# A change to a kernel

A Trainium2 kernel in raw Bass. Each change is traced through the code before it is run; then its result is given, and at the end why.

## The inputs

From the reference program:

~~~python
D_MODEL = 1024
BATCH = 1
SEQ = 256
DEPTH = 4
CHUNK = 64
Q_BLOCK = 128
N_MIXERS = 3
N_FOX = (DEPTH + 2) // 3
N_GLA = (DEPTH + 1) // 3
N_HGRN = DEPTH // 3
EPS = 1e-6
FOX_HEADS = 16
FOX_HEAD_DIM = D_MODEL // FOX_HEADS
FOX_IN = 4 * D_MODEL + FOX_HEADS
GLA_HEADS = 4
GLA_DK = D_MODEL // 2 // GLA_HEADS
GLA_DV = D_MODEL // GLA_HEADS
GLA_RANK = 16
GLA_TAU = 16.0
GLA_IN = 2 * GLA_HEADS * GLA_DK + 2 * D_MODEL + GLA_RANK
HGRN_EXPAND = 128
HGRN_HEADS = D_MODEL // HGRN_EXPAND
HGRN_DV = D_MODEL // HGRN_HEADS
HGRN_IN = 4 * D_MODEL
PEER_HEADS = 8
PEER_NKEYS = 128
PEER_EXPERTS = PEER_NKEYS * PEER_NKEYS
PEER_DQ = 256
PEER_TOPK = 16
PEER_TOKEN_BLOCK = 128
kernel_name = "hybrid_fox_gla_hgrn2_peer_trunk"
_drawn_inputs = setup_inputs
def setup_inputs(seed: int = 0) -> dict:
    key = jax.random.key(seed)
    ks = jax.random.split(key, 24)
    nrm = jax.random.normal
    D = D_MODEL
    f32 = jnp.float32
    return {
        "x": nrm(ks[0], (BATCH, SEQ, D), f32),
        "norm_mix": 1.0 + 0.05 * nrm(ks[1], (DEPTH, D), f32),
        "norm_ffn": 1.0 + 0.05 * nrm(ks[2], (DEPTH, D), f32),
        "fox_w_in": nrm(ks[3], (N_FOX, D, FOX_IN), f32) * D ** -0.5,
        "fox_b_f": 2.0 + 0.5 * nrm(ks[4], (N_FOX, FOX_HEADS), f32),
        "fox_q_gain": 1.0 + 0.05 * nrm(ks[5], (N_FOX, FOX_HEAD_DIM), f32),
        "fox_k_gain": 1.0 + 0.05 * nrm(ks[6], (N_FOX, FOX_HEAD_DIM), f32),
        "fox_w_out": nrm(ks[7], (N_FOX, D, D), f32) * D ** -0.5,
        "gla_w_in": nrm(ks[8], (N_GLA, D, GLA_IN), f32) * D ** -0.5,
        "gla_w_up": nrm(ks[9], (N_GLA, GLA_RANK, GLA_HEADS * GLA_DK), f32) * GLA_RANK ** -0.5,
        "gla_b_alpha": 0.1 * nrm(ks[10], (N_GLA, GLA_HEADS * GLA_DK), f32),
        "gla_out_gain": 1.0 + 0.05 * nrm(ks[11], (N_GLA, GLA_HEADS, GLA_DV), f32),
        "gla_w_out": nrm(ks[12], (N_GLA, D, D), f32) * D ** -0.5,
        "hgrn_w_in": nrm(ks[13], (N_HGRN, D, HGRN_IN), f32) * D ** -0.5,
        "hgrn_lb_logits": 0.5 * nrm(ks[14], (DEPTH, D), f32),
        "hgrn_out_gain": 1.0 + 0.05 * nrm(ks[15], (N_HGRN, HGRN_HEADS, HGRN_DV), f32),
        "hgrn_w_out": nrm(ks[16], (N_HGRN, D, D), f32) * D ** -0.5,
        "peer_w_q": nrm(ks[17], (DEPTH, D, PEER_HEADS * PEER_DQ), f32) * D ** -0.5,
        "peer_sub_keys": nrm(ks[18], (DEPTH, PEER_HEADS, 2, PEER_NKEYS, PEER_DQ // 2), f32) * (PEER_DQ // 2) ** -0.5,
        "peer_u": nrm(ks[19], (DEPTH, PEER_EXPERTS, D), f32) * D ** -0.5,
        "peer_v": nrm(ks[20], (DEPTH, PEER_EXPERTS, D), f32) * (PEER_HEADS * PEER_TOPK) ** -0.5,
    }
def setup_inputs(seed=0):
    import zlib
    import numpy as np
    out = dict(_drawn_inputs(seed))
    spreads = {}
    factors = {'fox_k_gain': 2.739}
    for name, (base, spread) in spreads.items():
        noise = np.random.default_rng([zlib.crc32(name.encode()), seed]).standard_normal(out[name].shape)
        drawn = base * np.exp(spread * noise) if base else spread * noise
        out[name] = __import__('jax').numpy.asarray(drawn.astype(out[name].dtype))
    for name, factor in factors.items():
        out[name] = (out[name] * factor).astype(out[name].dtype)
    return out
~~~

## The kernel

This version passes the check below. Parts that the changes do not touch are left out, as marked.

~~~python
from contextlib import ExitStack
import numpy as np
import concourse.bass as bass
from concourse import mybir
ALU = mybir.AluOpType
ACT = mybir.ActivationFunctionType
F32 = mybir.dt.float32
F32R = mybir.dt.float32r
U32 = mybir.dt.uint32
BF16 = mybir.dt.bfloat16
F16 = mybir.dt.float16
AX = mybir.AxisListType
P = 128
D = 1024
SEQ = 256
TT = SEQ // P
DC = D // P
# ... lines 18 to 23 left out
PH, NK, TOPK = 8, 128, 16
GATE_SCALE = 2.0 ** 14
NCH = NK
HALF = NCH // 2
# ... lines 28 to 31 left out
RAW, HI, LO = 4, 4, 2
# ... lines 33 to 37 left out
V_BANKS = (0, 2, 1, 3)
# ... lines 39 to 45 left out
QUERY_BANKS = (4, 5, 7)
SUMMED = 2 * PH - 2
KIND = ["fox", "gla", "hgrn", "fox"]
GROUPS = {"fox": 4, "gla": 3, "hgrn": 4}
# ... lines 50 to 56 left out
class Plan:
    def __init__(self):
        self.layers = []
        n = ev = tq = gu = fox = pw = 0
        for l, kind in enumerate(KIND):
# ... lines 62 to 71 left out
            n += NCH
            L["v"] = n
            n += NCH
# ... lines 75 to 79 left out
            else:
                L["masks"] = [(L["out"] + 1 + tt) % HI for tt in range(TT)]
                L["banks"] = CORE_BANKS[kind]
# ... lines 83 to 87 left out
GATE_AT = (GROUPS["fox"] - 1) * DC
PIECES = 2 * DC
PRM = {}
# ... lines 91 to 119 left out
def build(nc, stream, x, prm_d, wup_d, sk_d, out):
    N = PLAN.slabs
    with ExitStack() as ctx:
# ... lines 123 to 127 left out
        xx = sb("xx", [P, DC, 2, SEQ], F32R)
        xhi, xlo = xx[:, :, 0, :], xx[:, :, 1, :]
        big = sb("big", [P, NCH * SEQ])
        raw = sb("raw", [P, RAW, D])
        hi = sb("hi", [P, HI, D], F32R)
        lo = sb("lo", [P, LO, D], F32R)
# ... lines 134 to 151 left out
        ps = ctx.enter_context(nc.psum_tensor("ps", [P, 8, 512], F32))
        s_raw = [sem(f"s_raw{i}") for i in range(RAW)]
        s_hi, s_lo, s_used = sem("s_hi"), sem("s_lo"), sem("s_used")
# ... lines 155 to 178 left out
        s_xfree = sem("s_xfree")
        s_uc, s_uh = sem("s_uc"), sem("s_uh")
        s_whi, s_wlo = sem("s_whi"), sem("s_wlo")
# ... lines 182 to 252 left out
        def log_gate(L, h, tt=None):
            return xx[:, h] if tt is None else xx[:, h, :, tt * P:(tt + 1) * P]
        def early_heads(L):
            return HEADS[L["kind"]] * len(EARLY) // DC
        def chunk(j):
            return H[:, j, :] if isinstance(j, int) else H[:, bass.ds(j, 1), :].rearrange("p c t -> p (c t)")
        @block.sync
        def _(sp):
# ... lines 261 to 264 left out
            def load(n, s):
                sp.wait_ge(s_lo, n - RAW + 1)
                sp.dma_start(raw[:, s, :], stream[bass.ds(n, 1)].rearrange("o p c -> p (o c)")
                             if not isinstance(n, int) else stream[n]).then_inc(s_raw[s], 16)
# ... lines 269 to 279 left out
            def load_half_columns(n0):
                for j in range(DC):
                    n, nh, c = n0 + j, j // 4, 2 * (j % 4)
                    sp.wait_ge(s_lo, n - RAW + 1)
                    sp.dma_start(raw[:, n % RAW, :].rearrange("p (c w) -> p c w", c=2),
                                 stream[n0 + c:n0 + c + 2, :, nh * 512:(nh + 1) * 512].rearrange("c p w -> p c w")
                                 ).then_inc(s_raw[n % RAW], 16)
            def load_values_last(n0):
                for j in range(2 * DC):
                    n = n0 + j
                    sp.wait_ge(s_lo, n - RAW + 1)
                    sp.dma_start(raw[:, n % RAW, :], stream[n0 + (j + DC) % (2 * DC)]).then_inc(s_raw[n % RAW], 16)
            at = RAW
            for L in PLAN.layers:
                if L["kind"] == "fox":
                    n0 = L["in"] + GATE_AT
                    load_run(at, n0)
                    load_half_columns(n0)
                    at = n0 + DC
                else:
                    n0 = L["in"] + (GROUPS[L["kind"]] - 2) * DC
                    load_run(at, n0)
                    load_values_last(n0)
                    at = n0 + 2 * DC
            load_run(at, N)
            for i in range(4):
                tt, w = i % 2, slice(i // 2 * 512, (i // 2 + 1) * 512)
# ... lines 307 to 310 left out
        def _(pool):
# ... lines 312 to 318 left out
            nc.gpsimd.affine_select(out=ident[:], in_=ident[:], compare_op=ALU.not_equal, fill=1.0,
                                    base=0, pattern=[[-1, P]], channel_multiplier=1).then_inc(s_const, 1)
# ... lines 321 to 325 left out
            link(nc.gpsimd.affine_select(out=BIG0[:, 0:P], in_=BIG0[:, 0:P], compare_op=ALU.is_ge, fill=0.0,
                                         base=0, pattern=[[1, P]], channel_multiplier=-1))
            link(nc.gpsimd.tensor_copy(nur[:], BIG0[:, 0:P]))
            link(nc.gpsimd.iota(BIG0[:, P:P + 2 * TOPK], pattern=[[1, TOPK], [0, 2]], base=0, channel_multiplier=0,
                                allow_small_or_imprecise_dtypes=True))
            link(nc.gpsimd.tensor_copy(iap[:].rearrange("p a b -> p (a b)"), BIG0[:, P:P + 2 * TOPK]))
            link(nc.gpsimd.iota(BIG0[:, 0:P], pattern=[[1, P]], base=0, channel_multiplier=0,
# ... lines 333 to 335 left out
            link(nc.gpsimd.affine_select(out=maskb[:], in_=maskb[:], compare_op=ALU.is_ge, fill=NEG,
                                         base=0, pattern=[[-1, P]], channel_multiplier=1))
            nc.gpsimd.memset(sm[:, 59:60], 0.0).then_inc(s_const, 1)
            def keep(ap, pattern, base, cm):
                link(nc.gpsimd.affine_select(out=ap, in_=ap, compare_op=ALU.is_ge, fill=0.0,
                                             base=base, pattern=pattern, channel_multiplier=cm))
            norms = [0]
            def norm_power(out_, in_):
                norms[0] += 1
                pool.wait_ge(s_ss, norms[0])
                nc.gpsimd.tensor_tensor(out_, in_, minus_half.broadcast_to([P, in_.shape[1]]), ALU.pow).then_inc(s_sq, 1)
            def split_first(n0):
                for n in (n0, n0 + 1):
                    if n:
                        pool.wait_ge(s_lo, n)
                    pool.wait_ge(s_hi, n + 1)
                    if n >= LO:
                        pool.wait_ge(s_used, n - LO + 1)
                    nc.gpsimd.tensor_tensor(lo[:, n % LO, :], raw[:, n % RAW, :], hi[:, n % HI, :],
                                            ALU.subtract).then_inc(s_lo, 1)
# ... lines 356 to 365 left out
            def linear_constants():
# ... lines 367 to 387 left out
                link(nc.gpsimd.affine_select(out=MK[:, 7, :], in_=MK[:, 7, :], compare_op=ALU.not_equal,
                                             fill=1.0, base=0, pattern=[[-1, P]], channel_multiplier=1))
            for L in PLAN.layers:
# ... lines 391 to 393 left out
                if l:
                    pool.wait_ge(s_wlo, NCH * l)
# ... lines 396 to 410 left out
                else:
                    for tt in range(TT):
                        pool.wait_ge(s_used, L["out"] - 2 + tt)
                        nc.gpsimd.tensor_copy(hi[:, L["masks"][tt], :].rearrange("p (l t) -> p l t", t=P),
# ... lines 415 to 421 left out
        def _(act):
# ... lines 423 to 427 left out
            def round_slab(n, base):
                k = base % RAW
                act.wait_ge(s_raw[k], landed(n, base))
                if not (isinstance(n, int) and n < HI):
                    act.wait_ge(s_used, n - HI + 1)
                nc.scalar.copy(hi[:, base % HI, :], raw[:, k, :]).then_inc(s_hi, 1)
            def landed(n, base):
                return 16 * (n // RAW + 1) if isinstance(n, int) else (n + (RAW - base % RAW)) * (16 // RAW)
            def transposed(tau, gain, chunks=range(DC)):
                for c in chunks:
                    act.wait_ge(s_tp, DC * tau + (c | 1) + 1)
                    nc.scalar.activation(xhi[:, c, :], ps[:, c // 2, (c % 2) * SEQ:(c % 2 + 1) * SEQ], ACT.Copy,
                                         scale=1.0 if gain is None else prm[:, gain + c:gain + c + 1]
# ... lines 441 to 447 left out
            def evacuate(L, g):
# ... lines 449 to 456 left out
                for tt in (1, 0) if L["kind"] == "fox" and g == 2 else (0, 1):
                    for nh in range(2):
                        nc.scalar.activation(PR[:, tt, g * D + nh * 512:g * D + (nh + 1) * 512],
                                             ps[:, BANKS[g % 2] + 2 * tt + nh, :], fn,
                                             scale=MIX_SCALE[:, tt:tt + 1]).then_inc(s_ev, 1)
            def project_in(L):
                G = GROUPS[L["kind"]]
# ... lines 464 to 484 left out
            def evacuate_values(L, tt):
                g = GROUPS[L["kind"]] - 1
                act.wait_ge(s_used, L["in"] + DC * (g + 1))
                for nh in range(2):
                    nc.scalar.activation(PR[:, tt, g * D + nh * 512:g * D + (nh + 1) * 512],
                                         ps[:, BANKS[g % 2] + 2 * tt + nh, :], ACT.Copy,
# ... lines 491 to 575 left out
            def linear(L):
                kind, H_ = L["kind"], HEADS[L["kind"]]
                dv = D // H_
                banks = L["banks"]
                U = 2 * H_
                for u in range(U + 2):
                    if u == U + 1:
                        transposed(3 * L["l"] + 1, PRM[kind + "_gain"], EARLY)
                    if u < U:
# ... lines 585 to 588 left out
                        nc.scalar.activation(EB[:, u % 2].rearrange("p l t -> p (l t)"),
                                             ps[:, banks["decays"]:banks["decays"] + 2, :].rearrange("p b c -> p (b c)"),
# ... lines 591 to 597 left out
                    if u >= 2 and u % 2 == 0:
                        h = u // 2 - 1
                        act.wait_ge(s_gs, L["gu"] + u)
                        nc.scalar.copy(CS[:, h % 2, :], ps[:, banks["cross"], (h % 2) * P:(h % 2 + 1) * P]).then_inc(s_gc, 1)
                    if u >= 2:
# ... lines 603 to 605 left out
                        o = ps[:, banks["values"], (w % 2) * 256:(w % 2) * 256 + dv]
# ... lines 607 to 610 left out
            for L in PLAN.layers:
# ... lines 612 to 647 left out
                n0 = L["u"]
                for q in range(4):
                    act.wait_ge(s_xt, DC * l + 2 * q + 2)
                    nc.scalar.copy(xhi[:, 2 * q:2 * q + 2, :], XT[:, 2 * q:2 * q + 2, :]).then_inc(s_nhi, 1)
# ... lines 652 to 655 left out
                def u_steps(j0, j1):
                    with act.Fori(j0 // 4, j1 // 4) as i:
                        for s in range(4):
                            round_slab(i * 4 + (n0 + s + 2), n0 + s + 2)
# ... lines 660 to 665 left out
                for j in range(EXP_AT - 4, EXP_AT):
                    round_slab(n0 + j + 2, n0 + j + 2)
                    if j == EXP_AT - 1:
                        round_slab(n0 + j + 3, n0 + j + 3)
                    if j % 2:
                        u_pair(j // 4, j % 4)
                round_slab(n0 + EXP_AT + 3, n0 + EXP_AT + 3)
# ... lines 673 to 676 left out
                for j in range(EXP_AT, HALF):
                    if j >= EXP_AT + 2:
                        round_slab(n0 + j + 2, n0 + j + 2)
# ... lines 680 to 682 left out
                def sum_of(b):
                    return H[:, NCH - 4 + 2 * b:NCH - 2 + 2 * b, :]
# ... lines 685 to 687 left out
                def gelu_sums(i, b):
                    act.wait_ge(s_uh, i * 2 + (HALF // 2 * (l - 1) + b + 1))
                    nc.scalar.activation(H[:, bass.ds(i * 4 + 2 * b, 2), :].rearrange("p c t -> p (c t)"),
                                         sum_of(b).rearrange("p c t -> p (c t)"), ACT.Gelu).then_inc(s_cev, 1)
                def sum_step(i, s, first=False):
                    round_slab(i * 4 + (n0 + s + 2), n0 + s + 2)
# ... lines 694 to 702 left out
                with act.Fori(HALF // 4 + 1, NCH // 4 - 1) as i:
                    for s in range(4):
                        sum_step(i, s)
                for s in range(3):
                    sum_step(NCH // 4 - 1, s)
                round_slab(L["v"] + 1, L["v"] + 1)
                n0 = L["v"]
                def round_w(j, s, wait=True):
                    if wait:
                        act.wait_ge(s_used, j + (n0 - 3))
                    nc.scalar.copy(xhi[:, s, :], chunk(j)).then_inc(s_whi, 1)
                for half in range(2):
                    j0 = half * HALF
                    act.wait_ge(s_hm, GL * l + 2 + (half + 1) * GB)
                    for s in range(2):
                        if half == 0:
                            act.wait_ge(s_xfree, 2 * l + s + 1)
                        round_w(j0 + s, s, wait=half == 1)
                    if half == 0:
                        gelu_sums(NCH // 4 - 1, 0)
                        corrections(NCH // 4 - 1, 1)
                    def v_step(i, s, k):
                        n = k + (n0 + j0 + 2)
                        if not isinstance(i, int) or n < N:
                            round_slab(n, n0 + s + 2)
                        if not isinstance(i, int) or i == 0 or s < 2:
                            round_w(k + (j0 + 2), (s + 2) % 4, wait=not (isinstance(i, int) and half == 0 and k < 2))
                        if half == 0 and isinstance(i, int) and i == 0 and s == 0:
                            gelu_sums(NCH // 4 - 1, 1)
                    steps(act, HALF, v_step, first=True)
        @block.vector
        def _(dve):
# ... lines 735 to 743 left out
            def split_slab(n, base):
                dve.wait_ge(s_hi, n + 1)
                if not (isinstance(n, int) and n < LO):
                    dve.wait_ge(s_used, n - LO + 1)
                nc.vector.tensor_tensor(lo[:, base % LO, :], raw[:, base % RAW, :], hi[:, base % HI, :],
                                        ALU.subtract).then_inc(s_lo, 1)
            def transposed(tau, gain, chunks=range(DC)):
                for c in chunks:
                    dve.wait_ge(s_xhi, DC * tau + (c | 1) + 1)
                    nc.vector.scalar_tensor_tensor(
                        out=xlo[:, c, :], in0=ps[:, c // 2, (c % 2) * SEQ:(c % 2 + 1) * SEQ],
                        scalar=1.0 if gain is None else prm[:, gain + c:gain + c + 1], in1=xhi[:, c, :],
                        op0=ALU.mult, op1=ALU.subtract).then_inc(s_xlo, 1)
            def mean_squares(out_, in_, n):
                nc.vector.tensor_scalar(out_, in_, 1.0 / n, EPS, ALU.mult, ALU.add).then_inc(s_ss, 1)
                ab["sq"] += 1
                return ab["sq"]
            def residual(r, n, banks):
                for i in range(4):
                    nh, tt = divmod(i, 2)
# ... lines 764 to 767 left out
                    w = resid[:, tt, nh * 512:(nh + 1) * 512]
                    nc.vector.tensor_tensor(w, ps[:, banks[2 * tt + nh], :], w, ALU.add).then_inc(s_res, 1)
# ... lines 770 to 779 left out
            def scale_rows(stage, bank):
                dve.wait_ge(s_rr, ab["rr"])
                link(nc.vector.tensor_copy(RB[stage], ps[:, bank, 0:SEQ]))
# ... lines 783 to 791 left out
            def scaled_low(l, q):
                dve.wait_ge(s_nhi, 4 * l + q + 1)
                w = slice(2 * q, 2 * q + 2)
                nc.vector.tensor_tensor(xlo[:, w, :], XT[:, w, :], xhi[:, w, :], ALU.subtract).then_inc(s_nlo, 1)
# ... lines 796 to 854 left out
            def fox_core(L):
# ... lines 856 to 864 left out
                sig = lambda half: PR[:, :, 3 * D + half * 512:3 * D + (half + 1) * 512]
                def gate_out_of_psum(half):
                    dve.wait_ge(s_used, gate_slab + 4 * (half + 1))
                    for tt in range(TT):
                        nc.vector.tensor_scalar(sig(half)[:, tt, :], ps[:, 6 + tt, :], MIX_SCALE[:, tt:tt + 1],
                                                -87.0 if half == 0 else None, ALU.mult,
                                                *((ALU.max,) if half == 0 else ())).then_inc(s_fg, 1)
# ... lines 872 to 996 left out
            def linear_core(L):
                kind, H_ = L["kind"], HEADS[L["kind"]]
                dv = D // H_
                banks = L["banks"]
# ... lines 1001 to 1015 left out
                for u in range(U + 1):
# ... lines 1017 to 1042 left out
                    if u >= 1:
# ... lines 1044 to 1046 left out
                        half = ps[:, banks["scores"][w % 2]:banks["scores"][w % 2] + 2, :].rearrange("p b (l t) -> p b l t", t=P)
# ... lines 1048 to 1053 left out
                        nc.vector.copy_predicated(slots, picked[:, 0:4, :], half[:, 0]).then_inc(s_gm, 1)
                        dve.wait_ge(s_gs, g + 1)
                        dve.wait_ge(s_gm, g + 1)
                        ins = nc.vector.copy_predicated(slots, picked[:, 4:8, :], half[:, 1])
# ... lines 1058 to 1061 left out
                gain, tau = PRM[kind + "_gain"], 3 * L["l"] + 1
                transposed(tau, gain, EARLY[:2])
                dve.wait_ge(s_go, L["gu"] + U)
                late = mean_squares(sm[:, 24 + UA:24 + U], sm[:, 8 + UA:8 + U], dv)
                transposed(tau, gain, EARLY[2:])
# ... lines 1067 to 1070 left out
                transposed(tau, gain, LATE)
# ... lines 1072 to 1168 left out
            def split_w(k, n, s):
                dve.wait_ge(s_whi, n)
                nc.vector.tensor_tensor(xlo[:, s, :], chunk(k), xhi[:, s, :], ALU.subtract).then_inc(s_wlo, 1)
            def pairs(v, n):
# ... lines 1173 to 1175 left out
            def key_one_hots(i, half, at):
                dve.wait_ge(s_g, i + (at + 2))
                nc.vector.tensor_tensor(ohg[:, 1].rearrange("p t (a b) -> p t a b", b=2),
                                        pairs(iota16[:, half * HALF:(half + 1) * HALF], HALF),
                                        of_tokens(e2p, i, HALF), ALU.is_equal).then_inc(s_eq, 1)
            def row_one_hots(i):
                nc.vector.tensor_tensor(oh1[:].rearrange("p t (a b) -> p t a b", b=2), pairs(iota16[:], P),
# ... lines 1183 to 1189 left out
            def weigh(i, half, at):
                dve.wait_ge(s_g, i + (at + 3))
                v = H[:, half * HALF:(half + 1) * HALF, bass.ds(i * TB, TB)]
# ... lines 1193 to 1201 left out
            for L in PLAN.layers:
# ... lines 1203 to 1213 left out
                dve.wait_ge(s_lo, L["small"] + 2)
# ... lines 1215 to 1251 left out
                dve.wait_ge(s_lo, L["wq"] + 2)
# ... lines 1253 to 1264 left out
                        scaled_chunk(l, 2 * k - 13)
                fed, owed = [L["u"]], [0]
                def feed():
                    split_slab(fed[0], fed[0])
                    fed[0] += 1
                def spend(ns):
                    owed[0] += ns
                    while owed[0] >= ROUTE_SHARE and fed[0] <= L["u"] + HALF:
                        owed[0] -= ROUTE_SHARE
                        feed()
                feed()
                for q in range(4):
                    scaled_low(l, q)
                feed()
                for tt in range(TT):
                    route(L, tt, spend)
                while fed[0] < L["u"] + EXP_AT + 2:
                    feed()
                for tt in range(TT):
                    gate(L, tt)
                while fed[0] < L["u"] + PICKS_AT + 2:
                    feed()
                g0 = GL * l
                dve.wait_ge(s_g, g0 + 2)
                gT = ps[:, 7, 0:SEQ].unsqueeze(2).broadcast_to([P, SEQ, 2])
                link(nc.vector.tensor_scalar(gatep[:, 0], gT, GATE_SCALE, None, ALU.mult))
                mark(nc.vector.tensor_copy(e2p[:], ps[:, 6, SEQ:2 * SEQ].unsqueeze(2).broadcast_to([P, SEQ, 2])))
                nc.vector.tensor_copy(e1p[:], ps[:, 6, 0:SEQ].unsqueeze(2).broadcast_to([P, SEQ, 2])).then_inc(s_hm, 1)
                nc.vector.scalar_tensor_tensor(out=gatep[:, 1], in0=gT, scalar=GATE_SCALE, in1=gatep[:, 0],
                                               op0=ALU.mult, op1=ALU.subtract).then_inc(s_hm, 1)
                dve.wait_ge(s_hm, g0 + 2)
                key_one_hots(0, 0, g0)
                feed()
                row_one_hots(0)
                gated(0, 2 * GB * l)
                while fed[0] <= L["u"] + HALF:
                    feed()
                for half in range(2):
                    n0 = (L["u"] + HALF, L["v"])[half]
                    at, eq = g0 + half * GB, 2 * GB * l + half * GB
                    if half == 1:
                        split_w(0, NCH * l + 1, 0)
                    def sums(n, b):
                        dve.wait_ge(s_uc, n)
                        w = H[:, NCH - 4 + b:NCH - 2 + b, :]
                        nc.vector.tensor_tensor(w, ps[:, U_BANKS[b]:U_BANKS[b] + 2, 0:SEQ], w, ALU.add).then_inc(s_uh, 1)
                    def g_step(i, s, k):
                        first, last = isinstance(k, int) and k < 4, isinstance(k, int) and k >= HALF - 4
                        following = (0, 1, at + GB, eq + GB) if last else (i + 1, half, at, eq)
                        more = not (half == 1 and last)
                        split_slab(k + (n0 + 1), n0 + s + 1)
                        if half == 0 and (s == 2 or s == 0 and not first):
                            sums(i * 2 + (HALF // 2 * l + s // 2), 2 - s)
                        if half == 1 and first and s == 0:
                            sums(HALF // 2 * (l + 1), 2)
                        if half == 1 and not (isinstance(k, int) and k == HALF - 1):
                            split_w(k + 1, k + (NCH * l + 2), (s + 1) % 4)
                        if s == 1:
                            if first:
                                dve.wait_ge(s_cev, (1 + HALF) * l + 1 + HALF // 2 * (half + 1))
                            weigh(i, half, at)
                        if more and s == 1:
                            key_one_hots(*following[:3])
                        if more and s == 2:
                            row_one_hots(following[0])
                        if more and s == 3:
                            gated(following[0], following[3])
                    steps(dve, HALF, g_step, first=True)
                n0 = L["v"] + HALF
                dve.wait_ge(s_wlo, NCH * l + HALF)
                split_w(HALF, NCH * l + HALF + 1, 0)
                def v_step(i, s, k):
                    if not (isinstance(k, int) and k == HALF - 1):
                        split_slab(k + (n0 + 1), n0 + s + 1)
                        split_w(k + (HALF + 1), k + (NCH * l + HALF + 2), (s + 1) % 4)
                steps(dve, HALF, v_step)
                residual(2 * l + 2, L["end"], V_BANKS)
        @block.tensor
        def _(pe):
            def product(out_, lh, ll, rh, rl, start, stop):
# ... lines 1345 to 1386 stand in the diff
                ins.then_inc(s_used, 1)
            def last_step(n, c, banks, r=None):
                pe.wait_ge(s_lo, n + 1)
                for i in range(4):
                    nh, tt = divmod(i, 2)
                    t, w = slice(tt * P, (tt + 1) * P), slice(nh * 512, (nh + 1) * 512)
                    ins = product(ps[:, banks[2 * tt + nh], :], xhi[:, c, t], xlo[:, c, t],
                                  hi[:, n % HI, w], lo[:, n % LO, w], False, True)
                    ins.then_inc(s_fin if i < 3 else s_used, 1)
                for q in range(4) if r is not None else ():
                    for tt in range(TT):
                        resid_transposed(r, tt, (2 * q, 2 * q + 1), 2 if q < 2 else 3 if (q, tt) == (2, 0) else 4)
            def resid_transposed(r, tt, chunks, added):
                pe.wait_ge(s_res, 4 * r + added)
                for c in chunks:
                    ins = tile_transposed(c, tt, resid[:, tt, :])
                    if tt == 1:
                        ins.then_inc(s_tp, 1)
            def scale_spread(stage, bank):
                for tt in range(TT):
                    ins = nc.tensor.matmul(ps[:, bank, tt * P:(tt + 1) * P], ones[:].broadcast_to([P, P]),
                                           DG[stage][:, tt, :], start=True, stop=True)
                ins.then_inc(s_rr, 1)
            def tile_transposed(c, tt, rows):
                o = (c % 2) * SEQ + tt * P
                return nc.tensor.transpose(ps[:, c // 2, o:o + P], rows[:, c * P:(c + 1) * P], ident[:])
            def transposed(chunks, src):
                for c in chunks:
                    for tt in range(TT):
                        ins = tile_transposed(c, tt, src(tt))
                    ins.then_inc(s_tp, 1)
            def project_in(L):
                kind, tau = L["kind"], 3 * L["l"]
                for n in range(L["small"], L["in"]):
                    pe.wait_ge(s_xlo, DC * tau + 2)
                    col_step(n, n, ps[:, 0, 0:SEQ], tau)
                for g in range(GROUPS[kind] - (kind == "fox")):
                    if kind == "fox" and g == 2:
                        pe.wait_ge(s_ct, L["fox"] + 1)
                    if g == 1:
                        pe.wait_ge(s_xlo, DC * (tau + 1))
                        if kind == "hgrn":
                            pe.wait_ge(s_lbc, 2)
                        else:
                            pe.wait_ge(s_da, HANDED[L["l"]][0] + 1)
                    if g >= 2:
                        pe.wait_ge(s_ev, L["ev"] + 4 * (g - 1))
                    if g == 2 and kind != "fox":
                        pe.wait_ge(s_tqd, L["tq"] + HEADS[kind] // 2)
                        if kind == "gla":
                            pe.wait_ge(s_tqa, L["tq"] + HEADS[kind] // 2)
                    for c in range(DC):
                        n = L["in"] + g * DC + c
                        row_step(n, n, c, BANKS[g % 2], c == 0, c == DC - 1, tau if g == 0 else None)
                        if kind != "hgrn" and n == L["in"] + 2:
                            pe.wait_ge(s_dg, 2 * L["l"] + 1 - (L["l"] > 2))
                            scale_spread("mix", 1)
                        if kind == "fox":
                            fox_early(L, n - L["in"])
                        else:
                            linear_early(L, n - L["in"])
                        if kind == "hgrn" and n == L["in"]:
                            pe.wait_ge(s_lb, 1)
                            pe.wait_ge(s_xlo, DC * tau + 4)
                            for q in range(DC):
                                ins = nc.tensor.matmul(ps[:, q // 4, (q % 4) * P:(q % 4 + 1) * P],
                                                       lbs[:, q:q + 1].broadcast_to([P, P]), ident[:],
                                                       start=True, stop=True)
                            ins.then_inc(s_lbr, 1)
                        if kind == "gla" and n == L["in"] + 4:
                            pe.wait_ge(s_wup, 16)
                            pe.wait_ge(s_low, 2)
                            pe.wait_ge(s_xlo, DC * (tau + 1))
                            for tt in range(TT):
                                ins = nc.tensor.matmul(ps[:, 2 + tt, :], LOWT[0:GLA_RANK + 1, tt * P:(tt + 1) * P],
                                                       WUP[0:GLA_RANK + 1, :], start=True, stop=True)
                            ins.then_inc(s_z, 1)
            def chunks_transposed(L, banks, at=0):
                for b in banks:
                    for c in (2 * b, 2 * b + 1):
# ... lines 1467 to 1489 left out
            def fox(L):
# ... lines 1491 to 1497 left out
                def gate_piece(p):
                    j, q = divmod(p, 2)
                    n, half, c = gate_slab + j, j // 4, 2 * (j % 4) + q
                    if q == 0:
                        pe.wait_ge(s_lo, n + 1)
                    w = slice(q * 512, (q + 1) * 512)
                    for tt in range(TT):
                        t = slice(tt * P, (tt + 1) * P)
# ... lines 1506 to 1509 left out
                        ins = product(ps[:, 6 + tt, :], xhi[:, c, t], xlo[:, c, t],
                                      hi[:, n % HI, w], lo[:, n % LO, w], c == 0, c == DC - 1)
# ... lines 1512 to 1563 left out
            def fox_out(L):
                f, tau = L["fox"], 3 * L["l"] + 1
                gates = 4 * f + 3, 4 * f + 4
                heads = FOX_HEADS * (f + 1)
                free = (s_fg, gates[0]), (s_fg, gates[1]), (s_o, heads - 1), (s_o, heads)
                for c in range(DC - 1):
# ... lines 1570 to 1572 left out
                    row_step(L["out"] + c, L["out"] + c, c, None, c == 0, False, tau, FOX_BANKS, free if c == 0 else ())
                pe.wait_ge(s_xlo, DC * (tau + 1))
                last_step(L["out"] + DC - 1, DC - 1, FOX_BANKS, 2 * L["l"] + 1)
            def linear_out(L):
                units = L["gu"] + 2 * HEADS[L["kind"]]
                free = {"gla": ((s_gr, units), (s_gr, units), (s_gc, units // 2), (s_go, units)),
                        "hgrn": ((s_gx, units), (s_gx, units), (s_gr, units), (s_gr, units))}[L["kind"]]
                for c in range(DC - 1):
# ... lines 1581 to 1583 left out
                    row_step(L["out"] + c, L["out"] + c, c, BANKS[0], c == 0, False, 3 * L["l"] + 1, None,
                             free if c == 0 else ())
# ... lines 1586 to 1600 left out
            def decays(L, u):
# ... lines 1602 to 1608 left out
                for part in range(2):
                    for b in range(2):
                        ins = nc.tensor.matmul(ps[:, L["banks"]["decays"] + b, :], log_gate(L, h, tt)[:, part, :],
                                               hi[:, L["masks"][tt], b * 512:(b + 1) * 512],
                                               start=part == 0, stop=part == 1)
                ins.then_inc(s_gd, 1)
            def linear(L):
                kind, H_ = L["kind"], HEADS[L["kind"]]
                dv = D // H_
                G, banks = GROUPS[kind], L["banks"]
                vg = (G - 1) * D
                U = 2 * H_
                def scores(u):
# ... lines 1622 to 1628 left out
                    b = banks["scores"][u % 2]
                    if tt == 1:
                        nc.tensor.matmul(ps[:, banks["cross"], (h % 2) * P:(h % 2 + 1) * P], KS[:, h % 2, :],
# ... lines 1632 to 1637 left out
                    t = slice(tt * P, (tt + 1) * P)
                    nc.tensor.matmul(ps[:, b + 1, 3 * P:4 * P], TR[:, H_ + h, t], TR[:, h, t],
                                     start=True, stop=True).then_inc(s_gs, 1)
                def values(u):
# ... lines 1642 to 1647 left out
                    o = ps[:, banks["values"], (u % 2) * 256:(u % 2) * 256 + dv]
# ... lines 1649 to 1668 left out
            def key_scores(L, tt, queries=None):
                for b in range(4):
                    for q in range(4):
                        c = 4 * b + q
                        if queries is not None and c % 2 == 0:
                            if c < SUMMED:
                                pe.wait_ge(s_qs, SUMMED * queries + c + 2)
                            else:
                                pe.wait_ge(s_cev, (1 + HALF) * queries + 1)
                        ins = nc.tensor.matmul(ps[:, b, q * NK:(q + 1) * NK], QT[:, c, tt * P:(tt + 1) * P],
                                               SK[:, c * NK:(c + 1) * NK], start=True, stop=True)
                    ins.then_inc(s_sc, 1)
            def g_product(i, oh, at):
                pe.wait_ge(s_ohg, i + (oh + 1))
                pe.wait_ge(s_hm, i + (at + 2))
                for t in range(TB):
                    o = ps[:, 6 + t // 8, t % 8 * HALF:(t % 8 + 1) * HALF]
                    for q in range(2):
                        ins = nc.tensor.matmul(o, oh1[:, t, :], ohg[:, q, t, :], start=q == 0, stop=q == 1)
                ins.then_inc(s_g, 1)
            pe.wait_ge(s_const, 1)
            resid_transposed(0, 0, range(DC), 2)
            resid_transposed(0, 1, range(DC), 4)
            for L in PLAN.layers:
                l, kind = L["l"], L["kind"]
                project_in(L)
                if kind == "fox":
                    fox(L)
                    fox_out(L)
                else:
                    linear(L)
                    linear_out(L)
                c0 = (1 + HALF) * l + 1
                for c in range(2 * PH):
                    if 3 <= c <= SUMMED:
                        pe.wait_ge(s_qs, SUMMED * l + c - 2)
                    n, bank = L["wq"] + c, QUERY_BANKS[min(c, SUMMED) % 3]
                    if c < SUMMED:
                        sum_col_step(n, n, bank, tau=3 * l + 2 if c == 0 else None)
                    else:
                        col_step(n, n, ps[:, bank, (c % 2) * SEQ:(c % 2 + 1) * SEQ])
                    if c == 4:
                        pe.wait_ge(s_dg, 2 * l + 2 - (l > 1))
                        scale_spread("ffn", 6)
                pe.wait_ge(s_sk, 16 * (l + 1))
                key_scores(L, 0, l)
                n0 = L["u"]
                def u_steps(j0, j1):
                    with pe.Fori(j0 // 4, j1 // 4) as i:
                        for s in range(4):
                            if s % 2 == 0:
                                pe.wait_ge(s_cev, i * 2 + (c0 + s // 2 - 1))
                            col_step(i * 4 + (n0 + s), n0 + s, ps[:, 4 + s // 2, (s % 2) * SEQ:(s % 2 + 1) * SEQ])
                def sum_step(i, s, first=False, last=False):
                    if s == 2 and first:
                        pe.wait_ge(s_cev, c0 + HALF // 2)
                    if s % 2 == 0 and not first:
                        pe.wait_ge(s_uh, i * 2 + (HALF // 2 * (l - 1) + s // 2 - 1))
                    sum_col_step(i * 4 + (n0 + s), n0 + s, U_BANKS[s], (0, 1) if last and s == 3 else ())
                    if s == 0:
                        g_product(i, 2 * GB * l - GB, GL * l - GB)
                for j in range(4):
                    if j == 2:
                        pe.wait_ge(s_cev, c0)
                    col_step(n0 + j, n0 + j, ps[:, 4 + j // 2, (j % 2) * SEQ:(j % 2 + 1) * SEQ],
                             pairs=4 * l if j == 0 else None)
                u_steps(4, SCORES_AT)
                pe.wait_ge(s_rt, 3 * (TT * l + 1))
                key_scores(L, 1)
                u_steps(SCORES_AT, PICKS_AT)
                pe.wait_ge(s_route, TT * (l + 1))
                for w in range(3):
                    for tt in range(TT):
                        o = (w % 2) * SEQ + tt * P
                        ins = nc.tensor.transpose(ps[:, 6 + w // 2, o:o + P], ROUT[tt][:, w, :], ident[:])
                    if w:
                        ins.then_inc(s_g, 1)
                u_steps(PICKS_AT, HALF)
                for s in range(4):
                    sum_step(HALF // 4, s, first=True)
                with pe.Fori(HALF // 4 + 1, NCH // 4 - 1) as i:
                    for s in range(4):
                        sum_step(i, s)
                for s in range(4):
# ... lines 1753 to 1764 stand in the diff
def slabs_of_rows(w):
    n = w.shape[1] // D
    return w.reshape(DC, P, n, D).transpose(2, 0, 1, 3).reshape(n * DC, P, D)
def slabs_of_columns(w):
    n = w.shape[1] // P
    return w.reshape(DC, P, n, P).transpose(2, 1, 0, 3).reshape(n, P, D)
def narrow_slab(w):
    return slabs_of_columns(np.concatenate([w, np.zeros((D, P - w.shape[1]), w.dtype)], axis=1))
def kernel(x, norm_mix, norm_ffn, fox_w_in, fox_b_f, fox_q_gain, fox_k_gain, fox_w_out,
           gla_w_in, gla_w_up, gla_b_alpha, gla_out_gain, gla_w_out,
           hgrn_w_in, hgrn_lb_logits, hgrn_out_gain, hgrn_w_out,
           peer_w_q, peer_sub_keys, peer_u, peer_v):
    import concourse.bacc as bacc
    from concourse.bass_utils import run_bass_kernel_spmd
    stream = np.empty((PLAN.slabs, P, D), np.float32)
    def put(n, slabs):
        stream[n:n + len(slabs)] = slabs
    w_in = {"fox": fox_w_in, "gla": gla_w_in, "hgrn": hgrn_w_in}
    w_out = {"fox": fox_w_out, "gla": gla_w_out, "hgrn": hgrn_w_out}
    for L in PLAN.layers:
        l, kind = L["l"], L["kind"]
        which = L["fox"] if kind == "fox" else 0
        wi, wo = np.asarray(w_in[kind][which]), np.asarray(w_out[kind][which])
        wide = GROUPS[kind] * D
        if SMALL[kind]:
            put(L["small"], narrow_slab(wi[:, wide:]))
        put(L["in"], slabs_of_rows(wi[:, :wide]))
        put(L["out"], slabs_of_rows(wo))
        put(L["wq"], slabs_of_columns(np.asarray(peer_w_q[l])))
        u = np.asarray(peer_u[l]).reshape(P, NCH, DC, P)
        put(L["u"], u.transpose(1, 3, 2, 0).reshape(NCH, P, D))
        put(L["v"], np.asarray(peer_v[l]).reshape(P, NCH, D).transpose(1, 0, 2))
    def columns(a):
        return np.asarray(a).reshape(-1, DC, P).transpose(2, 0, 1).reshape(P, -1)
    prm = np.zeros((P, NPRM), np.float32)
    for name, a in (("mix", norm_mix), ("ffn", norm_ffn), ("gla_gain", gla_out_gain), ("hgrn_gain", hgrn_out_gain),
                    ("lb", hgrn_lb_logits)):
        c = columns(a)
        prm[:, PRM[name]:PRM[name] + c.shape[1]] = c
    for name, a in (("qg", fox_q_gain), ("kg", fox_k_gain)):
        a = np.asarray(a)
        prm[:, PRM[name]:PRM[name] + 2] = np.concatenate([a, a], axis=1).T
    prm[0:FOX_HEADS, PRM["bf"]:PRM["bf"] + 2] = np.asarray(fox_b_f).T
    wup = np.concatenate([np.asarray(gla_w_up[0]), np.asarray(gla_b_alpha)], axis=0)
    sk = np.asarray(peer_sub_keys).transpose(0, 4, 1, 2, 3).reshape(DEPTH, P, 2 * PH * NK)
    nc = bacc.Bacc("TRN2", target_bir_lowering=False, num_devices=1)
    arrays = {"stream": stream, "x": np.asarray(x).reshape(SEQ, D), "prm": prm, "wup": wup, "sk": sk}
    aps = {k: nc.dram_tensor(f"in_{k}", a.shape, F32, kind="ExternalInput").ap() for k, a in arrays.items()}
    out = nc.dram_tensor("out_0", (SEQ, D), F32, kind="ExternalOutput").ap()
    build(nc, aps["stream"], aps["x"], aps["prm"], aps["wup"], aps["sk"], out)
    r = run_bass_kernel_spmd(nc, [{f"in_{k}": np.ascontiguousarray(a) for k, a in arrays.items()}], core_ids=[0])
    return r.results[0]["out_0"].reshape(1, SEQ, D)
~~~

## The check

Each version is built for the chip and then run in the instruction-level simulator with its race detector on. The run must end, and the outputs must be finite and agree with the reference within bounds. A version can fail by a data race, a semaphore race, a deadlock, NaN or inf, wrong values, a read of memory that it has not written, or a refusal by the build. The simulator fills memory that was never written with NaN and refuses most reads of bytes that still belong to an earlier tile.

## Change 1, to the kernel above

~~~diff
--- before.py
+++ after.py
@@ -1345,42 +1345,52 @@
                 nc.tensor.matmul(out_, lh, rh, start=start, stop=False)
                 nc.tensor.matmul(out_, lh, rl, start=False, stop=False)
                 return nc.tensor.matmul(out_, ll, rh, start=False, stop=stop)
-            def row_step(n, base, c, bank, start, stop, tau=None, banks=None, free=()):
+            def row_step(n, base, c, bank, start, stop, tau=None, banks=None, free=(), weighed=None):
+                quarters = [(ps[:, bank + 2 * tt + nh if banks is None else banks[2 * tt + nh], :],
+                             slice(tt * P, (tt + 1) * P), slice(nh * 512, (nh + 1) * 512))
+                            for tt in range(TT) for nh in range(2)]
                 if tau is not None:
                     pe.wait_ge(s_xlo, DC * tau + c + 1)
+                if weighed is not None:
+                    pe.wait_ge(s_whi, weighed)
+                pe.wait_ge(s_hi, n + 1)
+                for i, (o, t, w) in enumerate(quarters):
+                    if free:
+                        pe.wait_ge(*free[i])
+                    nc.tensor.matmul(o, xhi[:, c, t], hi[:, base % HI, w], start=start, stop=False)
+                if weighed is not None:
+                    pe.wait_ge(s_wlo, weighed)
+                for o, t, w in quarters:
+                    nc.tensor.matmul(o, xlo[:, c, t], hi[:, base % HI, w], start=False, stop=False)
                 pe.wait_ge(s_lo, n + 1)
-                for tt in range(TT):
-                    t = slice(tt * P, (tt + 1) * P)
-                    for nh in range(2):
-                        w = slice(nh * 512, (nh + 1) * 512)
-                        o = bank + 2 * tt + nh if banks is None else banks[2 * tt + nh]
-                        if free:
-                            pe.wait_ge(*free[2 * tt + nh])
-                        ins = product(ps[:, o, :], xhi[:, c, t], xlo[:, c, t],
-                                      hi[:, base % HI, w], lo[:, base % LO, w], start, stop)
+                for o, t, w in quarters:
+                    ins = nc.tensor.matmul(o, xhi[:, c, t], lo[:, base % LO, w], start=False, stop=stop)
                 ins.then_inc(s_used, 1)
-            def col_step(n, base, out_, tau=None, freed=(), pairs=None):
-                pe.wait_ge(s_lo, n + 1)
+            def col_step(n, base, out_, tau=None, pairs=None):
+                pe.wait_ge(s_hi, n + 1)
                 for c in range(DC):
                     if tau is not None:
                         pe.wait_ge(s_xlo, DC * tau + c + 1)
                     if pairs is not None and c % 2 == 0:
                         pe.wait_ge(s_nlo, pairs + c // 2 + 1)
                     w = slice(c * P, (c + 1) * P)
-                    ins = product(out_, hi[:, base % HI, w], lo[:, base % LO, w], xhi[:, c, :], xlo[:, c, :],
-                                  c == 0, c == DC - 1)
-                    if c in freed:
-                        ins.then_inc(s_xfree, 1)
+                    nc.tensor.matmul(out_, hi[:, base % HI, w], xhi[:, c, :], start=c == 0, stop=False)
+                    nc.tensor.matmul(out_, hi[:, base % HI, w], xlo[:, c, :], start=False, stop=False)
+                pe.wait_ge(s_lo, n + 1)
+                for c in range(DC):
+                    w = slice(c * P, (c + 1) * P)
+                    ins = nc.tensor.matmul(out_, lo[:, base % LO, w], xhi[:, c, :], start=False, stop=c == DC - 1)
                 ins.then_inc(s_used, 1)
             def sum_col_step(n, base, bank, freed=(), tau=None):
-                pe.wait_ge(s_lo, n + 1)
+                pe.wait_ge(s_hi, n + 1)
                 for c in range(DC):
                     if tau is not None:
                         pe.wait_ge(s_xlo, DC * tau + c + 1)
-                    w = slice(c * P, (c + 1) * P)
-                    nc.tensor.matmul(ps[:, bank, :], hi[:, base % HI, w], xx[:, c, :, :].rearrange("p a t -> p (a t)"),
-                                     start=c == 0, stop=False)
-                    ins = nc.tensor.matmul(ps[:, bank, 0:SEQ], lo[:, base % LO, w], xhi[:, c, :],
+                    nc.tensor.matmul(ps[:, bank, :], hi[:, base % HI, c * P:(c + 1) * P],
+                                     xx[:, c, :, :].rearrange("p a t -> p (a t)"), start=c == 0, stop=False)
+                pe.wait_ge(s_lo, n + 1)
+                for c in range(DC):
+                    ins = nc.tensor.matmul(ps[:, bank, 0:SEQ], lo[:, base % LO, c * P:(c + 1) * P], xhi[:, c, :],
                                            start=False, stop=c == DC - 1)
                     if c in freed:
                         ins.then_inc(s_xfree, 1)
@@ -1753,12 +1763,16 @@
                     sum_step(NCH // 4 - 1, s, last=True)
                 for half in range(2):
                     n0 = L["v"] + half * HALF
+                    summed = ((s_uh, HALF // 2 * (l + 1) - 1),) * 4
                     def v_step(i, s, k):
-                        pe.wait_ge(s_wlo, k + (NCH * l + half * HALF + 1))
+                        weighed = k + (NCH * l + half * HALF + 1)
                         if half == 1 and isinstance(k, int) and k == HALF - 1:
+                            pe.wait_ge(s_wlo, weighed)
                             last_step(k + n0, s, V_BANKS, 2 * l + 2 if l < DEPTH - 1 else None)
                             return
-                        row_step(k + n0, n0 + s, s, None, isinstance(k, int) and half == 0 and k == 0, False, None, V_BANKS)
+                        row_step(k + n0, n0 + s, s, None, isinstance(k, int) and half == 0 and k == 0, False, None, V_BANKS,
+                                 weighed=weighed,
+                                 free=summed if half == 0 and isinstance(k, int) and k == 0 else ())
                         if half == 0 and s == 0:
                             g_product(i, 2 * GB * l + GB, GL * l + GB)
                     steps(pe, HALF, v_step, first=half == 0)
~~~

### Trace

**Step 1. The diff.**
- `row_step`: gains `weighed` and a `quarters` list. It waits on `s_xlo`, `s_whi` and `s_hi`, issues four hi×hi matmuls (with `free`), waits on `s_wlo`, issues four xlo×hi matmuls, waits on `s_lo`, then issues four xhi×lo matmuls.
- `col_step`: `freed` goes; the `s_hi` wait comes first, the hi products for all `c` follow, then the `s_lo` wait and the lo products.
- `sum_col_step`: same split. The `s_xfree` increments stay on the lo matmuls.
- V phase: the leading `s_wlo` wait moves into `row_step` or before `last_step`. The first step gets `free=summed` on `s_uh`.

**Step 2. Is the arithmetic the same?** `product` forms lh·rh, lh·rl and ll·rh. `row_step` has xhi·hi, xlo·hi and xhi·lo, the same three. `col_step` keeps hi·xhi, hi·xlo and lo·xhi. Four accumulation groups are now interleaved in `row_step`, but each `o` is its own bank: 0, 2, 1, 3, or `bank + 2*tt + nh`, or one of `FOX_BANKS`. A `start` therefore clears only its own bank's bits. In `col_step` the start is at c=0 of the first loop and covers one region. U step 1 shares bank 4 with step 0, but step 0 has finished all its adds by then, so a cleared bit costs nothing. In `sum_col_step` the c=0 start covers 512 columns and the lo products add to columns 0:256 afterwards. The values stand.

**Step 3. Operands read before their writer?** `s_hi` at n+1 follows the copy into `hi[:, n % HI]`, and the lo reads come after `s_lo`. For c=0 in U, `s_nlo` at 4l+1 follows `scaled_low`, which itself waited on `s_nhi`, so xhi and xlo are both ready. The second `col_step` loop touches chunks 0..7 only after the first loop waited for each. In V at k=0, l=0, `weighed` is 1: `s_whi` ≥ 1 means `xhi[:, 0]` is written and `s_wlo` ≥ 1 means `xlo[:, 0]` is. At k=63 in half 1 it is 128, and `last_step` gets its `s_wlo` wait explicitly. In the loop `k` is an expression, used in `wait_ge` as before.

**Step 4. Can a slot be overwritten too early?** `s_used` is on the last lo matmul. The Trainium skill's TensorE page says MATMULs start and complete in program order, so all twelve are done by then. ACT's reuse of a hi slot waits for `n - HI + 1`, which is that same step. `round_w(k+2)` into slot (s+2)%4 waits until slab L.v+j0+k-2 is used, the previous tenant. `s_xfree` for c=0 fires on a lo matmul issued after every hi matmul of the step, so chunk 0 of xx is idle. Slots 2 and 3 at k<2 use `wait=False`. `round_slab(L.v+2)` only gives `s_used` ≥ L.v-1, one slab short. `corrections(NCH // 4 - 1, 1)` stands ahead of it, and its body is left out; it is unchanged, and it must take steps 2 and 3 of the last trip before `s_uc`. The split leaves its `s_used` meaning intact.

**Step 5. What did the early `s_lo` wait order besides lo?** It also put the step's first PSUM write after DVE's work between splits n-1 and n. Everything up to split n-1 is still ordered by the previous step's end, and ACT's by `s_hi`. Each first write needs a DVE-reader check.
- Small slab, bank 0: `s_xlo` ≥ DC·tau+2 covers transposed chunks 0 and 1 of that bank.
- g=0: a leading `s_xlo` wait for all eight chunks stands before g=1, which points to banks 4 to 7 for g=0. Their DVE readers precede `residual`, and PE has already waited on its last `s_res`.
- g=1: `s_xlo` at DC·(tau+1) plus `s_lbc` or `s_da`.
- g≥2: `s_ev`; g=2 adds `s_ct`, or `s_tqd` and for gla `s_tqa`. `linear_early` and `fox_early` are left out, so any bank of theirs is undecided here.

**Step 6. Output projections.** `free` is indexed `2*tt+nh` in the old code and by `i` in the same tt-then-nh order now. The waits stand before each start write: `s_fg`, `s_o`, or `s_gr`, `s_gc`, `s_go`, `s_gx`. The incrementing lines are partly left out, but these name the bank consumers.

**Step 7. Queries.** c=0, 1, 2 write banks 4, 5, 7. `resid_transposed` waited for 4r+4, so `residual` has finished reading. c=3 needs `s_qs` ≥ 14l+1, query 0 of bank 4. c=14 needs 12, query 11 of bank 7. c=15 writes the other half of bank 7, whose reader goes with the pair. Closed by `pe.wait_ge(s_qs, SUMMED * l + c - 2)`.

**Step 8. U phase.** Banks 4 and 5 held queries 12 and 13; `key_scores(L, 0, l)` waited for `s_qs` ≥ 14l+14. Later pairs wait on `s_cev`. The first sum step follows `s_route`, which postdates the score reads; at s=2 it waits `c0 + HALF // 2`. For i=17, l=0, s=0 the wait is 34-32-1 = 1, the first `sums`; s=2 gives 2. These are direct DVE waits, so `s_lo` was not carrying them.

**Step 9. First V write.** Here the early `s_wlo` wait did carry something: `split_w(0)` comes after all of half 0's `sums`. Is it replaced? Half 0 has 16 trips: 16 sums at s=2 and 15 at s=0, 31 in all. One more comes in half 1, 32 per layer. `summed` is 32(l+1)-1: 31, 63, 95, 127, exactly the point reached at the end of half 0. The 32nd sum reads `U_BANKS[2]` and the next bank. It also followed `split_w(0)` and the split of slab L.v before, so neither old wait covered it; the accepted code already let V writes run beside it, and the s=2 wait on the bank 4 and 5 evacuation fits these being outside `V_BANKS`. `U_BANKS` itself is left out. ACT's reads of the freed pair precede `s_uc`, which `sums` waits on.

**Step 10. Could anything stall or be ambiguous?** Every new wait is implied by one already present: `s_hi` by `s_lo`, `s_whi` by `s_wlo`, `s_uh` at 31 by `split_w(0)`. No new cycle arises. The printed `s_hi`, `s_whi` and `s_uh` increments come from one engine each. No printed `col_step` caller passes `freed`. New operands are the old slices.

**Step 11. Weighing.** The riskiest new access is the hi×hi start matmul of V step 0 into banks that DVE's sums read. `summed` closes it with the right count. What remains is an unseen DVE read in the early transposes of the projection. The forecast is that the version passes.

Verdict before the run: it passes the check (chance of passing: 84 in 100).

### Result

The version passed the check. It also gave the right result on a Trainium2 chip.

## Why change 1 passed

A near version failed with a data race:

~~~text
PsumBankConflict: PSUM bank conflict (core 0): PE WRITE(ps) and the earlier DVE READ(ps) both use PSUM bank 2, partitions 0-31, and nothing orders them: the earlier instruction is DVE instruction #777 and engine PE is only synchronized with DVE instructions through #776.
Prior Instruction I-5428 : DVE TensorTensor wait:S[s_uc]>=31 out=[dt.float32@big_set+31744:[[32768, 128], [1, 512]]] in=[dt.float32@ps_set+1024:[[4096, 128], [512, 2], [1, 256]], dt.float32@big_set+31744:[[32768, 128], [1, 512]]] op=AluOpType.add  update:S[s_uh]++1
[cut]
~~~

From that version to this one:

~~~diff
--- before.py
+++ after.py
@@ -1764,4 +1764,5 @@
                 for half in range(2):
                     n0 = L["v"] + half * HALF
+                    summed = ((s_uh, HALF // 2 * (l + 1) - 1),) * 4
                     def v_step(i, s, k):
                         weighed = k + (NCH * l + half * HALF + 1)
@@ -1771,5 +1772,6 @@
                             return
                         row_step(k + n0, n0 + s, s, None, isinstance(k, int) and half == 0 and k == 0, False, None, V_BANKS,
-                                 weighed=weighed)
+                                 weighed=weighed,
+                                 free=summed if half == 0 and isinstance(k, int) and k == 0 else ())
                         if half == 0 and s == 0:
                             g_product(i, 2 * GB * l + GB, GL * l + GB)
~~~

The weakest place is the first V step of each layer. Its first matmuls now need only `s_whi`, `s_hi` and, in this version, `free=summed`. The old leading `s_wlo` wait followed DVE's `split_w(0)`, which is issued after all of half 0's `sums`. That wait therefore also kept PE off banks those sums still read.

The near version lacked `free`, and its message names the pair. DVE #777 reads `ps` from element 1024 in two runs 512 apart, so banks 2 and 3. It waits `s_uc` for 31 and writes H at 31744, which is chunk 124, or `NCH - 4`. That is `sums(..., 0)` at s=2 in the last trip of half 0 of layer 0: 2·15 + 1 = 31. `V_BANKS` is `(0, 2, 1, 3)`, so the second quarter of V step 0 writes bank 2. PE was ordered only through #776, likely the split just before the sum.

Half 0 issues 16 + 15 = 31 sums, and `summed` waits for `HALF // 2 * (l + 1) - 1`, which is 31 for layer 0. The deciding rule is in both the message and the Trainium skill's PSUM page: two engines on one bank and quadrant need an order.

The trace in hindsight. Step 9 decided it: it asked what the early `s_wlo` wait carried and counted 31 sums against `summed`. 

Step 5's banks 4 to 7 for g=0 are inferred, because `BANKS` is left out, and so is `linear_early`. Step 6 takes the consumers of the output banks from semaphore names. Step 4 leans on the unseen body of `corrections`, and steps 8 and 9 on the unseen `U_BANKS`. The near message fixes `U_BANKS[0]` as 2. The pass shows the checker found no conflict at these places, the 32nd sum beside the V writes included; it does not print their banks.

To carry over. When a wait is moved later so that some matmuls start sooner, list the other engine's PSUM reads that the wait ordered by program order, and check that a counted wait now covers the last of them before the first write to that bank.
